# A change to a kernel

A Trainium2 kernel in raw Bass for eight cores. Each change is traced through the code before it is run; then its result is given, and at the end why.

## The inputs

From the reference program:

~~~python
D_MODEL = 1024
BATCH = 8
SEQ = 4096
DEPTH = 2
N_MIXERS = 2
D_FF = 2816
D_PLE = 256
CONV_WIDTH = 3
RET_HEADS = 4
RET_QK_DIM = D_MODEL // RET_HEADS
RET_V_DIM = 2 * RET_QK_DIM
RET_CHUNK = 128
ROPE_BASE = 10000.0
NORM_EPS = 1e-6
N_CONV_LAYERS = (DEPTH + N_MIXERS - 1) // N_MIXERS
N_RET_LAYERS = DEPTH // N_MIXERS
N_NORMS = 8
FFN1_PRE, FFN1_POST, MIX_PRE, MIX_POST, FFN2_PRE, FFN2_POST, PLE_PRE, PLE_POST = range(N_NORMS)
kernel_name = "hybrid_shortconv_retention_macaron"
def setup_inputs(seed: int = 0) -> dict:
    key = jax.random.key(seed)
    ks = jax.random.split(key, 16)
    f32 = jnp.float32
    def w(k, shape, fan_in):
        return jax.random.normal(k, shape, f32) * (fan_in ** -0.5)
    ret_in_width = 2 * RET_HEADS * RET_QK_DIM + 2 * RET_HEADS * RET_V_DIM
    return {
        "x": jax.random.normal(ks[0], (BATCH, SEQ, D_MODEL), f32),
        "p": jax.random.normal(ks[1], (DEPTH, BATCH, SEQ, D_PLE), f32),
        "norm_g": 1.0 + 0.05 * jax.random.normal(ks[2], (DEPTH, N_NORMS, D_MODEL), f32),
        "ffn1_w_gate": w(ks[3], (DEPTH, D_MODEL, D_FF), D_MODEL),
        "ffn1_w_up": w(ks[4], (DEPTH, D_MODEL, D_FF), D_MODEL),
        "ffn1_w_down": w(ks[5], (DEPTH, D_FF, D_MODEL), D_FF),
        "ffn2_w_gate": w(ks[6], (DEPTH, D_MODEL, D_FF), D_MODEL),
        "ffn2_w_up": w(ks[7], (DEPTH, D_MODEL, D_FF), D_MODEL),
        "ffn2_w_down": w(ks[8], (DEPTH, D_FF, D_MODEL), D_FF),
        "conv_w_in": w(ks[9], (N_CONV_LAYERS, D_MODEL, 3 * D_MODEL), D_MODEL),
        "conv_w": w(ks[10], (N_CONV_LAYERS, CONV_WIDTH, D_MODEL), CONV_WIDTH),
        "conv_w_out": w(ks[11], (N_CONV_LAYERS, D_MODEL, D_MODEL), D_MODEL),
        "ret_w_in": w(ks[12], (N_RET_LAYERS, D_MODEL, ret_in_width), D_MODEL),
        "ret_w_out": w(ks[13], (N_RET_LAYERS, RET_HEADS * RET_V_DIM, D_MODEL), RET_HEADS * RET_V_DIM),
        "ple_w_proj": w(ks[14], (DEPTH, D_PLE, D_MODEL), D_PLE),
        "ple_w_gate": w(ks[15], (DEPTH, D_MODEL, D_MODEL), D_MODEL),
    }
~~~

## The kernel

This version passes the check below. Parts that the changes do not touch are left out, as marked.

~~~python
import numpy as np
import concourse.bass as bass
import concourse.mybir as mybir
from concourse.bass_utils import run_bass_kernel_spmd
F32 = mybir.dt.float32
BF16 = mybir.dt.bfloat16
AF = mybir.ActivationFunctionType
ALU = mybir.AluOpType
P = 128
D = 1024
KC = D // P
DFF = 2816
FC = DFF // P
DPLE = 256
TT = 512
NB = TT // P
EPS = 1e-6
H = 4
DK = 256
DV = 512
CH = 128
N_CORES = 8
SEQ = 4096
NT = SEQ // TT
NBLK = SEQ // P
UNIT = 1024
SLOT = 2 * UNIT
FFN1_PRE, FFN1_POST, MIX_PRE, MIX_POST, FFN2_PRE, FFN2_POST, PLE_PRE, PLE_POST = range(8)
SUBS = [("ffn", 0, 1, FFN1_POST, (0, MIX_PRE)), ("conv", 0, 0, MIX_POST, (0, FFN2_PRE)),
# ... lines 30 to 32 left out
LAST = len(SUBS) - 1
STAGE_OF = (0, 2, 3, 5, 6, 8, 10, 12)
FIRST_LAG = 13
SHIFT = {0: 0, 2: 3, 4: 0, 6: 3}
def ffn_units(l, w):
    return [("gu", w, l, f, g) for f in range(FC) for g in (0, 1)]
def conv_units():
    return [("ci", m, j) for m in range(KC) for j in (1, 2, 0)] + [("co", m) for m in range(KC)]
def ple_units(l):
    return [("pg", l, k) for k in range(KC)] + [("pp", l, k) for k in range(2)]
def reta_units():
    out = []
    for h in range(H):
        out += [("rk", h, 0), ("rk", h, 1)] + [("rv", h, kp) for kp in range(4)]
        out += [("rq", h, 0), ("rq", h, 1)]
    return out
def retb_units():
    return [("rg", c) for c in range(4 * H)] + [("ro", c) for c in range(4 * H)]
CELL = 512
NCELL = 34 * 4
NLOAD = NCELL // 4
SETF = FC // 2
SET = 7
STAGE = 2
SCRA = 7
SCRB = 4
NPX = 5
NPAIR = NBLK // 2
def weight_plan():
    plan = []
    def w(stage, units):
        assert len(units) % 2 == 0
        plan.extend(("w", tuple(units[i:i + 2]), stage) for i in range(0, len(units), 2))
    def room(name, stage, cells):
        plan.append(("s", name, stage, cells))
    def ffn(i, l, k, stage):
        w(stage, ffn_units(l, k))
        room(("stg", i), stage + 1, STAGE * 8)
        room(("hid", i, 1), stage + 1, FC // 2)
        room(("hid", i, 0), stage + 1, FC // 2)
        plan.extend(("q", (i, j), stage + 1) for j in range(SETF))
        room(("hid", i, 2), stage + 1, FC // 2)
    def ple(l, stage):
        room(("px", l, 0), stage, 8)
        room(("p", l, 0), stage, 4)
        w(stage, ple_units(l))
        room(("px", l, 1), stage, 8)
        room(("p", l, 1), stage, 4)
        room(("px", l, 2), stage, 8)
        room(("px", l, 3), stage, 8)
        room(("p", l, 2), stage, 4)
        room(("px", l, 4), stage, 8)
        room(("p", l, 3), stage, 4)
# ... lines 86 to 97 left out
class Ring:
    def __init__(self):
# ... lines 100 to 105 left out
        for e in weight_plan():
# ... lines 107 to 111 left out
            for o in occupant[s:s + n]:
                if o is not None and o not in before:
                    before.append(o)
            ent = {"kind": e[0], "slot": s, "n": n, "left": len(e[1]) if e[0] == "w" else 1, "on": False,
                   "stage": e[2], "name": e[1], "before": before, "id": len(self.entries)}
            if e[0] == "w":
# ... lines 118 to 134 left out
def hid_buffer(p):
    return p % 3 if p < NPAIR - 2 else 0 if p == NPAIR - 2 else 2
def hid_before(p):
    return max(n for n in range(p) if hid_buffer(n) == hid_buffer(p))
def schedule(ring):
# ... lines 140 to 143 left out
    holder = [None]
    normed = [0] * (LAST + 2)
    def add(*s):
        steps.append(s)
        if s[0] == "tail":
            normed[s[1] + 1] += 1
# ... lines 150 to 171 left out
    def need_unit(u):
        ent = ring.unit[u][0] if u in ring.unit else ring.set[u] if u in ring.set else ring.room[u]
        while not ent["on"]:
            n = ring.next
            pump(1, None, True)
            assert ring.next > n, u
    def done(u):
        ent = ring.unit[u][0] if u in ring.unit else ring.set[u] if u in ring.set else ring.room[u]
        ent["left"] -= 1
    def later(n, *step):
        pend.append([n, step])
    def tile_pace(t):
        pace[0] = 0 if t == 0 else 1 if t == NT - 1 else 3
# ... lines 185 to 198 left out
    def flush():
        while pend:
            tick(False)
    def gate_up(i, l, w, t, f):
        for g in (0, 1):
            need_unit(("gu", w, l, f, g))
        add("gu", i, t, f)
        if t == NT - 1:
            for g in (0, 1):
                done(("gu", w, l, f, g))
    def ffn(i, l, w, nxt, after):
        for s in range(NT // 2):
# ... lines 211 to 213 left out
            for f in range(FC + lag):
# ... lines 215 to 248 left out
                if t + 2 == NT and 13 <= f < 21 and f % 2 == 1:
                    add("xl", "res", i, (f - 13) // 2)
                if t + 2 == NT and f == FC - 4:
                    need_unit(("hid", i, 0))
# ... lines 253 to 263 left out
        for p in range(NPAIR):
# ... lines 265 to 287 left out
            if 1 <= p < NPAIR - 1:
                for n in range(2):
                    add("xl", "res", i, 2 * p + 2 + n)
            for n in range(3, NPAIR):
                if hid_before(n) == p:
# ... lines 293 to 310 left out
    def conv(i, nxt):
        for t in range(NT):
# ... lines 313 to 320 left out
            for m in range(KC):
# ... lines 322 to 328 left out
                if m >= 3 and m < 7:
                    add("xl", "res", i, t * NB + m - 3)
                if t == 0 and m == KC - 1:
                    add("gain", 2 + 2 * i)
# ... lines 333 to 343 left out
    def ple(i, l, nxt):
        last = i == LAST
        add("xl", "res", i, 0)
        add("xl", "res", i, 1)
        for s in range(NBLK + 3):
            t, n = divmod(s, NB)
# ... lines 350 to 381 left out
            if s + 2 < NBLK:
                add("xl", "res", i, s + 2)
    def ret(i, nxt):
        def half(hd, g, j):
# ... lines 386 to 436 left out
        for t in range(NT):
            end = t == NT - 1
            tile_pace(t)
            for c in range(8 if t == 0 else 0, 4 * H):
# ... lines 441 to 446 left out
                if c >= 8 and c % 2 == 0:
                    add("xl", "res", i, t * NB + (c - 8) // 2)
            if t == 2:
                add("gain", 3 + 2 * i)
# ... lines 451 to 481 left out
    for i, (kind, l, w, npost, pre) in enumerate(SUBS):
# ... lines 483 to 485 left out
        after = SUBS[i + 1][0] if not last else None
        def nxt(i=i, after=after):
            if after in ("conv", "ret"):
                add("xn", i + 1, 0)
# ... lines 490 to 501 left out
def xn_buffer(i, tag):
    kind = SUBS[i][0]
    if kind == "ffn":
        return (tag + SHIFT[i]) % 4
    if kind == "conv":
        return tag % 2
    if kind == "ple":
        return 2 if tag == NT - 2 else 3
    return tag % 2 if tag < NT else 0
def hidden_buffer(t, f):
    return t % 2 * 2 + f // 2 % 2
class Tally(dict):
    def mark(self, key):
        self[key] = len(self) + 1
class Counts:
    def __init__(self, steps, ring):
        self.gu, self.dq, self.ci, self.co, self.pm = Tally(), Tally(), Tally(), Tally(), Tally()
        self.post, self.pre = Tally(), Tally()
# ... lines 520 to 522 left out
        self.rg, self.ro = Tally(), Tally()
        self.xb, self.xl_before, self.xout = {}, {}, {}
        self.xn = {}
        self.pair, self.freed = {}, []
        xbs, xouts, xns = [], [0] * 4, [0] * 4
        hids, hls = [0] * 4, [0] * 3
        def take(key, *frees):
            n = len(self.freed)
            self.pair[key] = n
            self.freed.append(frees)
        def store(i, bi):
            s = self.xb["res", i, bi][0]
            xouts[s] += 16
            self.xout[i, bi] = (s, xouts[s])
        for s in steps:
# ... lines 538 to 580 left out
            elif k == "pe":
                a, b = s[2] - 1, s[2] - 2
                if 0 <= a < NBLK:
                    self.post.mark((s[1], a))
                    store(s[1], a)
                if s[1] != LAST and 0 <= b < NBLK:
                    self.pre.mark((s[1] + 1, b))
            elif k == "post":
                self.post.mark(s[1:])
            elif k == "tail":
                store(*s[1:])
                if s[1] != LAST:
                    self.pre.mark((s[1] + 1, s[2]))
            elif k == "pre":
# ... lines 595 to 597 left out
            elif k == "xl":
                u = len(xbs)
                xbs.append(s[1:])
                self.xb[s[1:]] = (u % 4, 16 * (u // 4 + 1))
                self.xl_before[s[1:]] = xbs[u - 4] if u >= 4 else None
            elif k == "xn":
# ... lines 604 to 622 left out
    def before(self, key):
        n = self.pair[key]
        return self.freed[n - 4] if n >= 4 else self.first_freed[n]
# ... lines 626 to 647 left out
    def set_left(self, name):
        i, j = name
        return [("dqw", self.dqw[i, j])] if j < SETF - 1 else [("dm", 7 * self.dq[i, NPAIR - 1])]
    def left(self, o):
        if o["kind"] == "w":
            return [self.unit_left(u) for u in o["name"]]
        return self.set_left(o["name"]) if o["kind"] == "q" else self.room_left(o["name"])
# ... lines 655 to 668 left out
def sub_of(kind, l, w):
    return next(i for i, s in enumerate(SUBS) if s[0] == kind and s[1] == l and s[2] == w)
def build(T=SEQ):
    assert T == SEQ
    nc = bass.Bass("TRN2", target_bir_lowering=False, dynamic_dma_scratch_size=4096)
    ring = Ring()
    steps = schedule(ring)
    C = Counts(steps, ring)
    ENT = ring.entries
    def din(name, shape):
        return nc.dram_tensor(name, list(shape), F32, kind="ExternalInput").ap()
# ... lines 680 to 690 left out
    y_d = nc.dram_tensor("y", [T, D], F32, kind="ExternalOutput").ap()
    xs_d = nc.dram_tensor("xs", [T, D], F32, kind="Internal").ap()
    xn_d = nc.dram_tensor("xn", [T, D], BF16, kind="Internal").ap()
    hid_d = nc.dram_tensor("hid", [NT, 2, P, FC, 2 * P], BF16, kind="Internal").ap()
    os_d = nc.dram_tensor("os", [H, T, DV], BF16, kind="Internal").ap()
    cms = []
    def enter(cm):
        cms.append(cm)
        return cm.__enter__()
    def sbuf(name, shape, dt):
        return enter(nc.sbuf_tensor(name, [P] + list(shape), dt))
    xb = sbuf("xb", [4, D], F32)
    xo = sbuf("xo", [2, D], BF16)
    gr = sbuf("gr", [3, D], F32)
# ... lines 705 to 712 left out
    SCR_BYTES = 34 * 1024
# ... lines 714 to 716 left out
    psum = enter(nc.psum_tensor("ps", [P, 8, 512], F32))
    psum16 = psum.bitcast(BF16)
    def view(ap, shape):
        if len(shape) == 2:
            return ap.rearrange("p (a b) -> p a b", a=shape[0])
        if len(shape) == 3:
            return ap.rearrange("p (a b c) -> p a b c", a=shape[0], b=shape[1])
        return ap
    def scr_f32(off, *shape):
        n = int(np.prod(shape))
        return view(scr[:, off // 4:off // 4 + n], shape)
    def scr_b16(off, *shape):
        n = int(np.prod(shape))
        return view(scr[:, off // 4:off // 4 + n // 2].bitcast(BF16), shape)
    def room_f32(name, off, *shape):
        n = int(np.prod(shape))
        at = ring.room[name]["slot"] * CELL + off // 2
        return view(wring[:, at:at + 2 * n].bitcast(F32), shape)
    def room_b16(name, off, *shape):
        n = int(np.prod(shape))
        at = ring.room[name]["slot"] * CELL + off // 2
        return view(wring[:, at:at + n], shape)
    def unit(u):
        at = ring.unit[u][1]
        return wring[:, at:at + UNIT]
# ... lines 742 to 748 left out
    def summed(i, p, k):
        at = 2816 * k
        if SHIFT[i] == 0:
            at += 16384 * (p % 2)
        elif p % 2:
            at += 8192
        else:
            at = at + 24576 if k < 3 else 2816 * (k - 3)
        return scr_b16(at, SETF, P)
    stage = {i: [room_f32(("stg", i), 8192 * j, 2, 2, TT) for j in range(STAGE)] for i in (0, 2, 4, 6)}
    S5, S1, S2, S7, S6 = range(5)
    def weight_set(i, j):
        at = ring.set[i, j]["slot"] * CELL
        return view(wring[:, at:at + SET * CELL], (SET, CELL))
    W1, W2, W3, W4, W5, W6, W7 = range(7)
    CVO = 16384
    bvt = scr_b16(CVO, KC, TT)
    UW = TT + 2
# ... lines 767 to 772 left out
    px = {(l, t): room_b16(("px", l, t), 0, KC, TT) for l in range(2) for t in range(NPX)}
    tab = [xb[:, 2 * j:2 * j + 2].rearrange("p a b -> p (a b)") for j in range(2)]
    cst = [view(tab[j][:, 0:3 * TT], (3, TT)) for j in range(2)]
    mask = view(tab[0][:, 3 * TT:4 * TT], (H, P))
# ... lines 777 to 779 left out
    on = [gtmp[:, 2 + 2 * j:4 + 2 * j].rearrange("p a b -> p (a b)").bitcast(BF16).rearrange("p (n e) -> p n e", n=NB) for j in range(2)]
# ... lines 781 to 790 left out
    BS, BO, BP, BD = 0, 1, 3, 6
# ... lines 792 to 795 left out
    def proj_bank(u):
        return pro_bank[u] if u < 8 else BP + u % 3
    def pair_of(key):
        return 2 * (C.pair[key] % 4)
    def both(b):
        return psum[:, b:b + 2].rearrange("p a b -> p (a b)")
    S = {}
    for name in (
# ... lines 804 to 811 left out
        S[name] = enter(nc.semaphore("s_" + name))
    s_w = [enter(nc.semaphore("s_w%d" % j)) for j in range(NLOAD)]
    s_stg = [enter(nc.semaphore("s_stg%d" % j)) for j in range(STAGE)]
    s_hst = [enter(nc.semaphore("s_hst%d" % j)) for j in range(4)]
    s_hld = [enter(nc.semaphore("s_hld%d" % j)) for j in range(3)]
    s_xin = [enter(nc.semaphore("s_xin%d" % j)) for j in range(4)]
    s_xout = [enter(nc.semaphore("s_xout%d" % j)) for j in range(4)]
    s_xno = [enter(nc.semaphore("s_xno%d" % j)) for j in range(2)]
    s_xni = [enter(nc.semaphore("s_xni%d" % j)) for j in range(4)]
    s_p = [enter(nc.semaphore("s_p%d" % j)) for j in range(4)]
    s_px = [enter(nc.semaphore("s_px%d" % j)) for j in range(NPX)]
    s_gr = [enter(nc.semaphore("s_gr%d" % j)) for j in range(3)]
    s_ktm = [enter(nc.semaphore("s_ktm%d" % j)) for j in range(2)]
    s_cs = [enter(nc.semaphore("s_cs%d" % j)) for j in range(2)]
    def xn_stored(i, bi):
        n = C.pre[i, bi] - 1
        return n % 2, 16 * ((n - 2 * NB) // 2 + 1)
    def hidden_stored(eng, i, t):
        for f in (SETF - 2, SETF - 1):
            b, n = C.hidden[i, t, f]
            eng.wait_ge(s_hst[b], n)
    def tables_free(eng, j):
        for bi in range(NBLK - 4 + 2 * j, NBLK - 2 + 2 * j):
            b, n = C.xout[4, bi]
            eng.wait_ge(s_xout[b], n)
            eng.wait_ge(S["xo"], C.pre[5, bi])
    def gain_slot(j):
        return j % 3, 16 * (j // 3 + 1)
    def blk(ap, bi):
        return ap[bi * P:(bi + 1) * P, :]
    def tensor(pe):
        def landed(u):
            ent = ring.unit[u][0]
            pe.wait_ge(s_w[ent["sem"]], ent["landed"])
        def banks_free(key):
            for name, n in C.before(key):
                pe.wait_ge(S[name], n)
# ... lines 849 to 966 left out
        def projection_read(u):
            hd, r = divmod(u, 8)
            if hd == NT * H:
                pe.wait_ge(S["gy"], r + 1)
            elif r in (0, 4):
                pe.wait_ge(S["rc"], 2 * hd + r // 4 + 1)
            elif r in (1, 5):
                pe.wait_ge(S["k1"], 2 * hd + r // 4 + 1)
            else:
                pe.wait_ge(S["v"], 4 * hd + (r - 2 if r < 4 else r - 4) + 1)
        def project_bank():
            u = pj[0]
            pj[0] += 1
            bank = proj_bank(u)
            if u < 8:
                for name, n in C.freed[ret_pairs[bank // 2]]:
                    pe.wait_ge(S[name], n)
            else:
                projection_read(pro_bank.index(bank) if u < 11 else u - 3)
            return psum[:, bank]
# ... lines 987 to 1009 left out
        def gate_early(c):
            if c == 0:
                b, n = C.xn[5, NT]
                pe.wait_ge(s_xni[b], n)
            bank = project_bank()
            landed(("rg", c))
            wt = unit(("rg", c))
            for k in range(KC):
                ins = pe.matmul(bank, wt[:, k * P:(k + 1) * P], xn[0][:, k], start=k == 0, stop=k == KC - 1)
            ins.then_inc(S["pj"], 1)
        def next_half(c, j):
            hd, n = divmod(c, NB)
            if hd + 1 < NT * H:
                project(hd + 1, n, j)
            else:
                gate_early(2 * n + j)
# ... lines 1026 to 1109 left out
                ins.then_inc(S["tr"], 1)
            elif k == "gu":
                gate_up(*s[1:])
            elif k == "dq":
                down(*s[1:])
            elif k == "ci":
                conv_in(*s[1:])
            elif k == "co":
                conv_out(*s[1:])
            elif k == "pm":
                embed(*s[1:])
            elif k == "rp":
                project(0, *s[1:])
            elif k == "ra":
                scores(s[1])
            elif k == "rb":
                next_half(s[1], 0)
                retain(s[1])
            elif k == "rc":
                next_half(s[1], 1)
            elif k == "rg":
                gates(*s[1:])
            elif k == "ro":
                ret_out(*s[1:])
    def scalar(act):
        def pre_squares(r, slot):
            if r > 1:
                act.wait_ge(S["xsq"], r - 1)
            act.activation(junkx[:], xb[:, slot], AF.Square, scale=1.0 / 32.0,
                           accum_out=stat[:, 12 + r % 4:13 + r % 4]).then_inc(S["xsq"], 1)
        def down_squares(i, bi):
            q = C.post[i, bi]
            act.wait_ge(S["fix"], 4 * C.dq[i, bi // 2] - (0 if bi % 2 else 2))
            if q > 1:
                act.wait_ge(S["ysq"], q - 1)
            else:
                act.wait_ge(S["warm"], 1)
            act.activation(junky[:], both(pair_of(("dq", i, bi // 2, bi % 2))), AF.Square, scale=2.0 / 32.0,
                           accum_out=stat[:, q % 4:q % 4 + 1]).then_inc(S["ysq"], 1)
        def first_copy(m):
            act.wait_ge(S["tr"], m + 1)
            act.activation(xn[0][:, :, m * P:(m + 1) * P],
                           psum16[:, 2 * m].rearrange("p (k t) -> p k t", k=KC), AF.Copy).then_inc(S["fx"], 1)
        def scaled_out(c):
            hd, n = divmod(c, NB)
            if n == 0 and hd >= 2:
                act.wait_ge(S["oso%d" % (hd % 2)], 16 * (hd // 2))
            act.wait_ge(S["or"], c + 1)
            act.activation(on[hd % 2][:, n], psum[:, BO + n % 2], AF.Copy,
                           scale=stat[:, 28 + c % 2:29 + c % 2]).then_inc(S["on"], 1)
        def value(hd, n):
            u = 8 * hd + (n + 2 if n < 2 else n + 4)
            if u == 2:
                act.wait_ge(S["small"], 48)
            act.wait_ge(S["pj"], u + 1)
            act.activation(vt[hd % 2][:, n], psum[:, proj_bank(u)], AF.Copy, scale=dkh[:, hd % H:hd % H + 1]).then_inc(S["v"], 1)
        def half(c, j):
            hd, n = divmod(c, NB)
            if hd + 1 < NT * H:
                if n in (1, 3):
                    value(hd + 1, n - 1 + j)
            else:
                g = 2 * n + j
                u = 8 * NT * H + g
                act.wait_ge(S["pj"], u + 1)
                act.wait_ge(S["k0"], 2 * NT * H)
                if g >= 3:
                    act.wait_ge(S["gy"], g - 2)
                act.activation(sga[g % 3], psum[:, proj_bank(u)], AF.Silu).then_inc(S["gs"], 1)
        def store_hidden(i, t, f):
            b, n = C.hidden[i, t, f // 2]
            act.wait_ge(S["hh"], C.gu[i, t, f])
            act.dma_start(out=hid_d[t, :, :, f - 1:f + 1].rearrange("h p f t -> p h f t"), in_=hs[b]).then_inc(s_hst[b], 16)
        before = None
        for s in steps:
            k = s[0]
            if k == "first":
                n = s[1]
                if n == 0:
                    act.wait_ge(S["init"], 1)
                    act.activation(junky[:, 0:1], negh[:], AF.Square).then_inc(S["warm"], 1)
                act.wait_ge(s_xin[n], 16)
                pre_squares(n + 1, n)
                if n > 1:
                    first_copy(n - 2)
            elif k == "turn":
                act.wait_ge(S["tr"], NB + s[1] + 1)
                act.activation(xn[1][:, :, s[1] * P:(s[1] + 1) * P],
                               psum16[:, pair_of(s)].rearrange("p (k t) -> p k t", k=KC), AF.Copy).then_inc(S["fx"], 1)
            elif k == "fcopy":
                first_copy(NB - 2)
                first_copy(NB - 1)
            elif k == "pre":
                slot, n = C.xb["pre", 0, s[1]]
                act.wait_ge(s_xin[slot], n)
                pre_squares(C.pre[0, s[1]], slot)
            elif k == "gu":
                c = C.gu[s[1:]]
                b = pair_of(s)
                act.wait_ge(S["gate"], c)
                if c > 2:
                    act.wait_ge(S["hh"], c - 2)
                act.activation(sg[c % 2], psum[:, b], AF.Silu).then_inc(S["sg"], 1)
                if before is not None and before[2] % 2:
                    store_hidden(*before)
                before = s[1:]
            elif k == "sum":
                if s[2] == 1 and s[3] == 0:
                    store_hidden(*before)
                    before = None
            elif k == "cp":
                i, p, part = s[1:]
                q = C.dq[i, p]
                b0, b1 = pair_of(("dq", i, p, 0)), pair_of(("dq", i, p, 1))
                if part == 0:
                    if p == 0:
                        act.wait_ge(S["hh"], C.gu[i, NT - 1, FC - 1])
                        hidden_stored(act, i, NT - 2)
                        hidden_stored(act, i, NT - 1)
                    elif p > 1:
                        act.wait_ge(S["fix"], 4 * (q - 2))
                    act.wait_ge(S["dm"], 7 * (q - 1) + 1)
                    act.activation(m5[p % 2], psum[:, b0 + 1], AF.Copy).then_inc(S["dmc"], 1)
                elif part == 1:
                    act.wait_ge(S["dm"], 7 * (q - 1) + 2)
                    act.activation(m4[p % 2], psum[:, b1], AF.Copy).then_inc(S["dmc"], 1)
                else:
                    act.wait_ge(S["dm"], 7 * (q - 1) + 3)
                    act.activation(m1[p % 2], psum[:, b0], AF.Copy).then_inc(S["dmc"], 1)
            elif k == "fix":
                down_squares(s[1], 2 * s[2])
                down_squares(s[1], 2 * s[2] + 1)
            elif k == "post" and SUBS[s[1]][0] != "ffn":
                i, bi = s[1:]
                q = C.post[i, bi]
                t, n = divmod(bi, NB)
                kind = SUBS[i][0]
                if kind == "conv":
                    act.wait_ge(S["co"], C.co[i, t, n])
                    b = pair_of(("co", i, t, n))
                else:
                    act.wait_ge(S["ro"], C.ro[i, t, n])
                    b = pair_of(("ro", i, t, n))
                act.wait_ge(S["ysq"], q - 1)
                act.activation(junky[:], both(b), AF.Square, scale=1.0 / 32.0,
                               accum_out=stat[:, q % 4:q % 4 + 1]).then_inc(S["ysq"], 1)
            elif k == "tail":
                i, bi = s[1:]
                if i != LAST:
                    act.wait_ge(S["xsum"], C.post[i, bi])
                    pre_squares(C.pre[i + 1, bi], C.xb["res", i, bi][0])
            elif k == "ci":
                c = C.ci[s[1:]]
                m = s[3]
                b = pair_of(s)
                act.wait_ge(S["ci1"], c)
                if c > 2:
                    act.wait_ge(S["bv"], c - 2)
                act.activation(ct[c % 2], psum[:, b], AF.Copy).then_inc(S["cc"], 1)
                if c == 1:
                    act.wait_ge(S["small"], 48)
                act.wait_ge(S["cu"], c)
                act.activation(ct[c % 2], ub[c % 2][:, 2:TT + 2], AF.Copy, scale=cw[:, 16 + m:17 + m]).then_inc(S["cm"], 1)
            elif k == "pe":
                i, n = s[1:]
                a, b = n - 1, n - 2
                if 0 <= a < NBLK:
                    q = C.post[i, a]
                    act.wait_ge(S["e"], C.pm[i, a])
                    act.wait_ge(S["ysq"], q - 1)
                    act.activation(junky[:], eb[a % 3], AF.Square, scale=1.0 / 32.0,
                                   accum_out=stat[:, q % 4:q % 4 + 1]).then_inc(S["ysq"], 1)
                if n < NBLK:
                    act.wait_ge(S["pgm"], C.pm[i, n])
                    if n >= 3:
                        act.wait_ge(S["xsum"], C.post[i, n - 3])
                    act.activation(eb[n % 3], both(pair_of(("bg", i, n))), AF.Sigmoid).then_inc(S["sgm"], 1)
                if i != LAST and 0 <= b < NBLK:
                    act.wait_ge(S["xsum"], C.post[i, b])
                    pre_squares(C.pre[i + 1, b], C.xb["res", i, b][0])
            elif k == "rp":
                if s[1] in (1, 3):
                    value(0, s[1] - 1 + s[2])
            elif k == "ra":
                c = s[1]
                if c > 0:
                    scaled_out(c - 1)
            elif k == "rb":
                c = s[1]
                h = c // NB % H
                half(c, 0)
                act.wait_ge(S["in"], c + 1)
                if c > 0:
                    act.wait_ge(S["osq"], c)
                act.activation(junky[:, 0:DV], psum[:, BO + c % 2], AF.Square, scale=float(DV ** -0.5),
                               accum_out=stat[:, 24 + c % 2:25 + c % 2]).then_inc(S["osq"], 1)
                act.wait_ge(S["sup"], c + 1)
                act.activation(stb[h], sta[h], AF.Copy).then_inc(S["sb"], 1)
            elif k == "rc":
                half(s[1], 1)
            elif k == "rz":
                scaled_out(4 * NT * H - 1)
            elif k == "rg":
                t, c = s[1:]
                n = C.rg[t, c]
                act.wait_ge(S["rg"], n)
                act.wait_ge(S["gy"], 8 if n <= 4 else n + 4)
                if n == 1:
                    act.wait_ge(S["oso0"], 8 * NT * H)
                    act.wait_ge(S["oso1"], 8 * NT * H)
                act.activation(sgb[n % 4], psum[:, pair_of(("rg", t, c - c % 2)) + c % 2], AF.Silu).then_inc(S["gs"], 1)
    def vector(dve):
        def pre_scale(r, slot, gain):
            if 3 <= r <= 2 * NB + 2:
                dve.wait_ge(S["tr"], r - 2)
            elif r > 2 * NB + 2:
                dve.wait_ge(s_xno[(r - 1) % 2], 16 * ((r - 2 * NB - 3) // 2 + 1))
            gs, gn = gain_slot(gain)
            dve.wait_ge(s_gr[gs], gn)
            dve.wait_ge(S["xr"], r)
            dve.scalar_tensor_tensor(out=xo[:, (r - 1) % 2], in0=xb[:, slot], scalar=stat[:, 20 + r % 4:21 + r % 4],
                                     in1=gr[:, gs], op0=ALU.mult, op1=ALU.mult).then_inc(S["xo"], 1)
        def post(i, bi, y):
            q = C.post[i, bi]
            slot, landed = C.xb["res", i, bi]
            gs, gn = gain_slot(1 + 2 * i)
            dve.wait_ge(s_gr[gs], gn)
            dve.wait_ge(S["yr"], q)
            dve.scalar_tensor_tensor(out=y, in0=y, scalar=stat[:, 8 + q % 4:9 + q % 4], in1=gr[:, gs],
                                     op0=ALU.mult, op1=ALU.mult).then_inc(S["yn"], 1)
            dve.wait_ge(s_xin[slot], landed)
            dve.wait_ge(S["yn"], q)
            dve.tensor_tensor(out=xb[:, slot], in0=y, in1=xb[:, slot], op=ALU.add).then_inc(S["xsum"], 1)
        def turn_first(hd, g, j):
            t = hd // H
            u = 8 * hd + 2 * g
            n = 2 * hd + g // 2
            bank = psum[:, proj_bank(u)]
            cs = cst[t % 2]
            if j == 0:
                if hd % H == 0 and g == 0:
                    dve.wait_ge(s_cs[t % 2], 16 * (t // 2 + 1))
                dve.wait_ge(S["pj"], u + 1)
                if n > 0:
                    dve.wait_ge(S["k1"], n)
                dve.tensor_tensor(out=rb[0], in0=bank, in1=cs[:, 1], op=ALU.mult).then_inc(S["rb0"], 1)
            else:
                if n > 0:
                    dve.wait_ge(S["k0"], n)
                dve.tensor_tensor(out=rc, in0=bank, in1=cs[:, 0], op=ALU.mult).then_inc(S["rc"], 1)
        def turn_second(hd, g, j):
            t = hd // H
            u = 8 * hd + 2 * g + 1
            n = 2 * hd + g // 2
            bank = psum[:, proj_bank(u)]
            cs = cst[t % 2]
            dst = (kt if g == 0 else qt)[hd % 2]
            if j == 0:
                dve.wait_ge(S["pj"], u + 1)
                if n > 0:
                    dve.wait_ge(S["k0"], n)
                dve.tensor_tensor(out=rb[1], in0=bank, in1=cs[:, 2], op=ALU.mult).then_inc(S["rb1"], 1)
            else:
                dve.wait_ge(S["rb1"], n + 1)
                dve.tensor_tensor(out=bank, in0=bank, in1=cs[:, 0], op=ALU.mult).then_inc(S["rbk"], 1)
                dve.wait_ge(S["rbk"], n + 1)
                dve.tensor_tensor(out=dst[:, 1], in0=bank, in1=rb[0], op=ALU.add).then_inc(S["k1"], 1)
                dve.wait_ge(S["rc"], n + 1)
                dve.tensor_tensor(out=dst[:, 0], in0=rc, in1=rb[1], op=ALU.add).then_inc(S["k0"], 1)
        def gated_early(g):
            dve.wait_ge(S["gs"], g + 1)
            if g == 0:
                dve.wait_ge(S["ot"], 64)
            dve.tensor_tensor(out=yr[0][:, g], in0=sga[g % 3], in1=ot[:, g], op=ALU.mult).then_inc(S["gy"], 1)
        rot2 = [None]
        dve.memset(negh[:], -0.5).then_inc(S["init"], 1)
        for s in steps:
            k = s[0]
            if k == "first":
                pre_scale(s[1] + 1, s[1], 0)
            elif k == "pre":
                pre_scale(C.pre[0, s[1]], C.xb["pre", 0, s[1]][0], 0)
            elif k == "gu":
                c = C.gu[s[1:]]
                b = pair_of(s)
                i, t, f = s[1:]
                dve.wait_ge(S["up"], c)
                dve.wait_ge(S["sg"], c)
                if f % 2 == 0:
                    hb, hn = C.hidden[i, t, f // 2]
                    if hn > 16:
                        dve.wait_ge(s_hst[hb], hn - 16)
                dve.tensor_tensor(out=hs[hidden_buffer(t, f)][:, :, f % 2], in0=sg[c % 2].rearrange("p (h t) -> p h t", h=2),
                                  in1=psum[:, b + 1].rearrange("p (h t) -> p h t", h=2), op=ALU.mult).then_inc(S["hh"], 1)
            elif k == "sum":
                i, p, part = s[1:]
                h = hid[i, hid_buffer(p)]
                o = [summed(i, p, k) for k in range(5)]
                if part == 0:
                    dve.wait_ge(s_hld[hid_buffer(p)], C.hload[i, p])
                    if p == 0:
# ... lines 1411 to 1444 left out
            elif k == "tail":
                i, bi = s[1:]
                if i != LAST:
                    pre_scale(C.pre[i + 1, bi], C.xb["res", i, bi][0], 2 + 2 * i)
            elif k == "ci":
                i, t, m = s[1:]
# ... lines 1451 to 1476 left out
            elif k == "pe":
# ... lines 1478 to 1485 left out
                if 0 <= a < NBLK:
                    post(i, a, eb[a % 3])
                if i != LAST and 0 <= b < NBLK:
                    pre_scale(C.pre[i + 1, b], C.xb["res", i, b][0], 2 + 2 * i)
            elif k == "rp":
                g, j = s[1:]
# ... lines 1492 to 1498 left out
            elif k == "ra":
# ... lines 1500 to 1503 left out
                if c == 0:
                    dve.wait_ge(S["mask"], 16)
                    tables_free(dve, 1)
                dve.wait_ge(S["sk"], c + 1)
                dve.tensor_tensor(out=scm[c % 2], in0=psum[:, BS, 0:P], in1=mask[:, h], op=ALU.mult).then_inc(S["st"], 1)
# ... lines 1509 to 1545 left out
    def gpsimd(pool):
        def rsqrt(mean, total, out, add, done_sq, n, sq, added, powered):
            pool.wait_ge(S[done_sq], n)
            pool.tensor_scalar(out=stat[:, total:total + 1], in0=stat[:, mean:mean + 1], scalar1=add, scalar2=None,
                               op0=ALU.add).then_inc(S[added], 1)
            pool.wait_ge(S[added], n)
            pool.tensor_tensor(out=stat[:, out:out + 1], in0=stat[:, total:total + 1], in1=negh[:],
                               op=ALU.pow).then_inc(S[powered], 1)
        def post(i, bi):
            q = C.post[i, bi]
            eps = 4.0 * EPS if SUBS[i][0] == "ffn" else EPS
            rsqrt(q % 4, 4 + q % 4, 8 + q % 4, eps, "ysq", q, None, "ya", "yr")
        def pre(i, bi):
            r = C.pre[i, bi]
            rsqrt(12 + r % 4, 16 + r % 4, 20 + r % 4, EPS, "xsq", r, None, "xa", "xr")
        def load(ent, held):
# ... lines 1562 to 1568 left out
            for o in ent["before"]:
                for name, n in C.left(o):
                    pool.wait_ge(S[name], n)
            at = ent["slot"] * CELL
            pool.dma_start(out=wring[:, at:at + SLOT], in_=wp_d[ent["src"]]).then_inc(s_w[ent["sem"]], 16)
        def load_stage(i, j):
            n = ring.set[i, j]["src"]
            if j < STAGE:
                for o in ring.room["stg", i]["before"]:
                    for name, m in C.left(o):
                        pool.wait_ge(S[name], m)
            else:
                pool.wait_ge(S["qw"], SET * C.sets[i, j - STAGE])
            pool.dma_start(out=stage[i][j % STAGE].rearrange("p a b c -> p (a b c)"), in_=wq_d[n]).then_inc(s_stg[j % STAGE], 16)
# ... lines 1583 to 1603 left out
        def load_p(l, k):
            for o in ring.room["p", l, k]["before"]:
                for name, n in C.left(o):
                    pool.wait_ge(S[name], n)
            pool.dma_start(out=pall[l, k], in_=pt_d[l, :, :, k * D:(k + 1) * D]).then_inc(s_p[k], 16)
        pool.dma_start(out=ident[:], in_=c_ident).then_inc(S["id"], 16)
        pool.wait_ge(S["init"], 1)
        for s in steps:
# ... lines 1612 to 1634 left out
            elif k == "tail":
                if s[1] != LAST:
                    pre(s[1] + 1, s[2])
            elif k == "pe":
                i, n = s[1:]
                a, b = n - 1, n - 2
                if 0 <= a < NBLK:
                    post(i, a)
                if i != LAST and 0 <= b < NBLK:
                    pre(i + 1, b)
            elif k == "rb":
                c = s[1]
                h = c // NB % H
                if c == 0:
                    pool.wait_ge(S["small"], 48)
                pool.wait_ge(S["osq"], c + 1)
                pool.tensor_scalar(out=stat[:, 26 + c % 2:27 + c % 2], in0=stat[:, 24 + c % 2:25 + c % 2],
                                   scalar1=eq[:, h:h + 1], scalar2=None, op0=ALU.add).then_inc(S["oa"], 1)
                pool.wait_ge(S["oa"], c + 1)
                pool.tensor_tensor(out=stat[:, 28 + c % 2:29 + c % 2], in0=stat[:, 26 + c % 2:27 + c % 2], in1=negh[:],
                                   op=ALU.pow).then_inc(S["or"], 1)
    def sync(sp):
        def load_gain(j):
            l, n = (0, FFN1_PRE) if j == 0 else (SUBS[(j - 1) // 2][1], SUBS[(j - 1) // 2][3]) if j % 2 else SUBS[j // 2 - 1][4]
            gs, _ = gain_slot(j)
            if j >= 3:
                o = j - 3
                if o % 2:
                    sp.wait_ge(S["yn"], C.post[(o - 1) // 2, NBLK - 1])
                else:
                    sp.wait_ge(S["xo"], max(C.pre[o // 2, b] for b in range(NBLK)))
            sp.dma_start(out=gr[:, gs], in_=ng_d[l, n]).then_inc(s_gr[gs], 16)
        def load_x(kind, i, bi):
            slot, _ = C.xb[kind, i, bi]
            o = C.xl_before[kind, i, bi]
            if o is not None:
                if o[0] == "pre":
                    sp.wait_ge(S["xo"], C.pre[0, o[2]])
                else:
                    os_, on_ = C.xout[o[1], o[2]]
                    sp.wait_ge(s_xout[os_], on_)
                    if o[1] != LAST:
                        sp.wait_ge(S["xo"], C.pre[o[1] + 1, o[2]])
            if i > 0:
                fs, fn = C.xout[i - 1, bi]
                sp.wait_ge(s_xout[fs], fn)
            if i == 5 and bi < NB:
                for name, n in C.room_left("a"):
                    sp.wait_ge(S[name], n)
            sp.dma_start(out=xb[:, slot], in_=blk(x_d if i == 0 else xs_d, bi)).then_inc(s_xin[slot], 16)
        def stored(i, t):
            for bi in range(t * NB, (t + 1) * NB):
                s, n = xn_stored(i, bi)
                sp.wait_ge(s_xno[s], n)
        def load_xn(i, tag):
            kind = SUBS[i][0]
            b, _ = C.xn[i, tag]
            t = tag
            if kind == "ffn":
                before = SUBS[i - 1][0] if i > 0 else None
                if tag >= 4:
                    sp.wait_ge(S["up"], C.gu[i, tag - 4, FC - 1])
                elif before == "conv":
                    if tag == 0:
                        sp.wait_ge(S["dm"], 7 * C.dq[i - 2, NPAIR - 1])
                    elif tag < 3:
                        sp.wait_ge(S["ci0"], C.ci[i - 1, NT - 3 + tag, KC - 1])
                    else:
                        sp.wait_ge(S["co"], C.co[i - 1, NT - 1, NB - 1])
                elif before == "ple":
                    if tag < 2:
                        sp.wait_ge(S["dm"], 7 * C.dq[i - 2, NPAIR - 1])
                    else:
                        sp.wait_ge(S["pm"], C.pm[i - 1, (NT - 3 + tag) * NB - 1])
                elif before == "ret":
                    if tag < 2:
                        sp.wait_ge(S["rg"], C.rg[NT - 1 if tag else 0, 4 * H - 1])
                    else:
                        sp.wait_ge(S["ro"], C.ro[i - 1, NT - 1, NB - 1])
            elif kind == "conv":
                if tag > 1:
                    sp.wait_ge(S["ci0"], C.ci[i, tag - 2, KC - 1])
                else:
                    sp.wait_ge(S["dm"], 7 * C.dq[i - 1, NPAIR - 2])
            elif kind == "ple":
                if tag in (NT - 2, NT - 3):
                    sp.wait_ge(S["dm"], 7 * C.dq[i - 1, NPAIR - 1])
                else:
                    sp.wait_ge(S["pm"], C.pm[i, (NT - 2) * NB - 1])
            else:
                if tag < 2:
                    sp.wait_ge(S["dm"], 7 * C.dq[i - 1, NPAIR - 2])
                elif tag <= NT:
                    sp.wait_ge(S["pj"], 8 * H * (tag - 1))
                else:
                    sp.wait_ge(S["rg"], C.rg[tag - NT - 1, 4 * H - 1])
                t = tag if tag < NT else tag - NT
            stored(i, t)
            sp.dma_start_transpose(out=xn[b], in_=xn_d[t * TT:(t + 1) * TT, :]).then_inc(s_xni[b], 16)
        def load_px(l, t):
            room_free(("px", l, t))
            stored(sub_of("ple", l, 0), t)
            sp.dma_start_transpose(out=px[l, t], in_=xn_d[t * TT:(t + 1) * TT, :]).then_inc(s_px[t], 16)
        def room_free(name):
            for o in ring.room[name]["before"]:
                for w, n in C.left(o):
                    sp.wait_ge(S[w], n)
        def load_hidden(i, p):
            if p < 3:
                room_free(("hid", i, p))
            else:
                sp.wait_ge(S["dm"], 7 * C.dq[i, hid_before(p)] - 3)
                sp.wait_ge(S["hsum"], 5 * C.sums[i, hid_before(p)])
            hidden_stored(sp, i, p // 2)
            sp.dma_start(out=hid[i, hid_buffer(p)], in_=hid_d[p // 2, p % 2]).then_inc(s_hld[hid_buffer(p)], 16)
        def store_x(i, bi):
            slot, _ = C.xb["res", i, bi]
            sp.wait_ge(S["xsum"], C.post[i, bi])
            sp.dma_start(out=blk(y_d if i == LAST else xs_d, bi), in_=xb[:, slot]).then_inc(s_xout[slot], 16)
        def store_xn(i, bi):
            s, n = xn_stored(i, bi)
            sp.wait_ge(S["xo"], C.pre[i, bi])
            sp.dma_start(out=blk(xn_d, bi), in_=xo[:, s]).then_inc(s_xno[s], 16)
        def store_o(hd):
            t, h = divmod(hd, H)
            sp.wait_ge(S["on"], 4 * hd + 4)
            sp.dma_start(out=os_d[h, t * TT:(t + 1) * TT, :].rearrange("(n p) e -> p n e", p=P),
                         in_=on[hd % 2]).then_inc(S["oso%d" % (hd % 2)], 16)
        def turn_k(hd):
            sp.wait_ge(S["k0"], 2 * hd + 1)
            if hd == 0:
                room_free("a")
            if hd >= 2:
                sp.wait_ge(S["bd"], 4 * hd - 4)
            for dc in range(2):
                sp.dma_start_transpose(out=ktm[hd % 2][:, :, dc * P:(dc + 1) * P],
                                       in_=kt[hd % 2][:, dc]).then_inc(s_ktm[hd % 2], 16)
        for s in steps:
            k = s[0]
            if k == "gain":
                load_gain(s[1])
            elif k == "hold":
                sp.wait_ge(S["gate"], C.gu[0, 0, s[1]])
            elif k == "xl":
                load_x(*s[1:])
            elif k == "xn":
                load_xn(*s[1:])
            elif k == "px":
                load_px(*s[1:])
            elif k == "hl":
                load_hidden(*s[1:])
            elif k == "small":
                sp.dma_start(out=cw[:], in_=cw_d).then_inc(S["small"], 16)
                sp.dma_start(out=dkh[:], in_=c_dk).then_inc(S["small"], 16)
                sp.dma_start(out=eq[:], in_=c_eq).then_inc(S["small"], 16)
            elif k == "pre":
                if s[1] >= 2 * NB:
                    store_xn(0, s[1])
            elif k == "tail":
                store_x(*s[1:])
                if s[1] != LAST:
                    store_xn(s[1] + 1, s[2])
            elif k == "pe":
                i, n = s[1:]
                a, b = n - 1, n - 2
                if 0 <= a < NBLK:
                    store_x(i, a)
                if i != LAST and 0 <= b < NBLK:
                    store_xn(i + 1, b)
            elif k == "mask":
                tables_free(sp, 0)
                sp.dma_start(out=mask, in_=c_mask.rearrange("p (h i) -> p h i", h=H)).then_inc(S["mask"], 16)
            elif k == "cs":
                t = s[1]
                if t == 1:
                    tables_free(sp, 1)
                if t > 1:
                    sp.wait_ge(S["k0"], 2 * H * (t - 1))
                sp.dma_start(out=cst[t % 2], in_=c_cs[:, :, t * TT:(t + 1) * TT]).then_inc(s_cs[t % 2], 16)
            elif k == "ra":
                if s[1] % NB == 0 and s[1] > 0:
                    store_o(s[1] // NB - 1)
            elif k == "rp":
                if s[1:] == (0, 1):
                    turn_k(0)
            elif k == "rb":
                if s[1] % NB == 1 and s[1] // NB + 1 < NT * H:
                    turn_k(s[1] // NB + 1)
            elif k == "rz":
                store_o(NT * H - 1)
            elif k == "ot":
                t = s[1]
                if t == 0:
                    room_free("b")
                else:
                    sp.wait_ge(S["gy"], 16 * t)
                for h in range(H):
                    hd = t * H + h
                    sp.wait_ge(S["oso%d" % (hd % 2)], 16 * (hd // 2 + 1))
                    sp.dma_start_transpose(out=ot[:, 4 * h:4 * h + 4], in_=os_d[h, t * TT:(t + 1) * TT, :]).then_inc(S["ot"], 16)
        for slot in range(4):
            sp.wait_ge(s_xout[slot], max(n for (i, bi), (sl, n) in C.xout.items() if sl == slot))
    with nc.Block() as block:
        block.tensor(tensor)
        block.scalar(scalar)
        block.vector(vector)
        block.gpsimd(gpsimd)
        block.sync(sync)
    for cm in reversed(cms):
        cm.__exit__(None, None, None)
    return nc
def make_consts(T):
    f32 = np.float32
    gam = np.array([1.0 - 2.0 ** (-5 - h) for h in range(H)], dtype=np.float64)
    idx = np.arange(CH, dtype=np.float64)
    mask = np.zeros((P, H, P), dtype=f32)
    eq = np.zeros((P, H), dtype=f32)
    dk = np.zeros((P, H), dtype=f32)
    for h in range(H):
        m = np.where(idx[None, :] >= idx[:, None], gam[h] ** -float(CH), 0.0)
        mask[:, h, :] = m.astype(f32)
        eq[:, h] = (EPS / gam[h] ** (2.0 * (idx + 1.0))).astype(f32)
        dk[:, h] = (gam[h] ** (CH - 1.0 - idx) * (DK ** -0.5)).astype(f32)
    half = DK // 2
    inv_freq = (1.0 / (np.float32(10000.0) ** np.linspace(0.0, 1.0, half, dtype=f32))).astype(f32)
    pos = np.arange(T, dtype=f32)
    ang = (inv_freq[:, None] * pos[None, :]).astype(f32)
    cs = np.stack([np.cos(ang), np.sin(ang), -np.sin(ang)], axis=1).astype(f32)
    return {"c_ident": np.eye(P, dtype=f32), "c_mask": mask.reshape(P, H * P), "c_dk": dk, "c_eq": eq, "c_cs": cs}
def pack_weights(w):
    out = []
    def cols(m, c0, n):
        return m[:, c0:c0 + n].reshape(-1, P, n).transpose(1, 0, 2).reshape(P, -1)
    def one(u):
        k = u[0]
        if k == "gu":
            m = w["ffn%d_w_%s" % (u[1], "up" if u[4] else "gate")][u[2]]
            return cols(m, u[3] * P, P)
        if k == "ci":
            return cols(w["conv_w_in"][0], u[2] * D + u[1] * P, P)
        if k == "co":
            return w["conv_w_out"][0][u[1] * P:(u[1] + 1) * P]
        if k == "pg":
            return w["ple_w_gate"][u[1]][u[2] * P:(u[2] + 1) * P]
        if k == "pp":
            return w["ple_w_proj"][u[1]][u[2] * P:(u[2] + 1) * P]
        rin = w["ret_w_in"][0]
        if k == "rq":
            return cols(rin, u[1] * DK + u[2] * P, P)
        if k == "rk":
            return cols(rin, H * DK + u[1] * DK + u[2] * P, P)
        if k == "rv":
            m = rin[u[2] * 2 * P:(u[2] + 1) * 2 * P]
            return cols(m, 2 * H * DK + u[1] * DV, DV)
        if k == "rg":
            return cols(rin, 2 * H * DK + H * DV + u[1] * P, P)
        return w["ret_w_out"][0][u[1] * P:(u[1] + 1) * P]
    for e in weight_plan():
        if e[0] == "w":
            out.append(np.concatenate([one(u) for u in e[1]], axis=1))
    return np.ascontiguousarray(np.stack(out))
def pack_sets(w):
    out = []
    for l in range(2):
        for n in (1, 2):
            m = w["ffn%d_w_down" % n][l].reshape(2, SETF, P, D)
            out.append(m.transpose(1, 2, 0, 3).reshape(SETF, P, 2 * D))
    return np.ascontiguousarray(np.concatenate(out))
_WNAMES = ["ffn1_w_gate", "ffn1_w_up", "ffn1_w_down", "ffn2_w_gate", "ffn2_w_up", "ffn2_w_down",
           "conv_w_in", "conv_w_out", "ret_w_in", "ret_w_out", "ple_w_proj", "ple_w_gate"]
def in_maps_of(inputs, T, cores):
    f32 = np.float32
    shared = make_consts(T)
    weights = {k: np.asarray(inputs[k], dtype=f32) for k in _WNAMES}
    shared["wpk"] = pack_weights(weights)
    shared["wqk"] = pack_sets(weights)
    shared["norm_g"] = np.ascontiguousarray(np.repeat(np.asarray(inputs["norm_g"], dtype=f32)[:, :, None, :], P, axis=2))
    cw = np.asarray(inputs["conv_w"], dtype=f32)[0]
    shared["cw"] = np.ascontiguousarray(cw.reshape(3 * KC, P).T)
    x = np.asarray(inputs["x"], dtype=f32)
    p = np.asarray(inputs["p"], dtype=f32)
    maps = []
    for c in range(cores):
        m = dict(shared)
        m["x"] = np.ascontiguousarray(x[c][:T])
        m["pt"] = np.ascontiguousarray(p[:, c, :T].transpose(0, 2, 1).reshape(2, 2, P, T).transpose(0, 2, 1, 3))
        maps.append(m)
    return maps
def kernel(**inputs):
    nc = build(SEQ)
    res = run_bass_kernel_spmd(nc, in_maps_of(inputs, SEQ, N_CORES), core_ids=list(range(N_CORES)), trace=False)
    out = np.stack([np.asarray(r["y"]) for r in res.results], axis=0)
    return out.astype(np.float32)
~~~

## The check

Each version is built for the chip and then run in the instruction-level simulator with its race detector on. The run must end, and the outputs must be finite and agree with the reference within bounds. A version can fail by a data race, a semaphore race, a deadlock, NaN or inf, wrong values, a read of memory that it has not written, or a refusal by the build. The simulator fills memory that was never written with NaN and refuses most reads of bytes that still belong to an earlier tile.

## Change 1, to the kernel above

~~~diff
--- before.py
+++ after.py
@@ -1257,7 +1257,9 @@
                 i, bi = s[1:]
                 if i != LAST:
                     act.wait_ge(S["xsum"], C.post[i, bi])
-                    pre_squares(C.pre[i + 1, bi], C.xb["res", i, bi][0])
+                    slot = C.xb["res", i, bi][0]
+                    act.dma_start(out=blk(xs_d, bi), in_=xb[:, slot]).then_inc(s_xout[slot], 16)
+                    pre_squares(C.pre[i + 1, bi], slot)
             elif k == "ci":
                 c = C.ci[s[1:]]
                 m = s[3]
@@ -1791,9 +1793,7 @@
                 if s[1] >= 2 * NB:
                     store_xn(0, s[1])
             elif k == "tail":
-                store_x(*s[1:])
-                if s[1] != LAST:
-                    store_xn(s[1] + 1, s[2])
+                store_xn(s[1] + 1, s[2])
             elif k == "pe":
                 i, n = s[1:]
                 a, b = n - 1, n - 2
~~~

### Trace

1. Hunks.
   - Hunk 1, `scalar`, step `tail`: after the `xsum` wait, ACT starts a DMA from `xb[:, slot]` to `blk(xs_d, bi)`, adding 16 to `s_xout[slot]`. `pre_squares` follows on the same slot.
   - Hunk 2, `sync`, step `tail`: `store_x` goes, with its wait `sp.wait_ge(S["xsum"], C.post[i, bi])` and its store. `store_xn(s[1] + 1, s[2])` loses its LAST guard.

2. Does any `tail` step carry LAST, so that its store vanishes or `C.pre[8, ..]` is looked up? STAGE_OF has eight entries, so LAST is 7. SHIFT and `stage` name 0, 2, 4 and 6 as ffn, 5 is the retention, and `load_xn` treats ple as a predecessor of an ffn. Subs 3 and 7 are thus ple, whose per-block work is `pe`: its branches call `store_x` and test `i != LAST`. The bodies of `ple` and SUBS are partly left out, but `store_x` in `pe` covers the last sub's output through `y_d if i == LAST`. So a `tail` is from 0, 1, 2, 4, 5 or 6, and `xs_d` is the right target.

3. Names and operands. `slot`, `blk`, `xs_d` and `s_xout` are all bound in `build` before `scalar`, or locally in the branch. `slot` in the `pre` branch is reassigned before each use. Both DMA sides are F32 with 128 rows of 1024, so there is no cast; ACT is a hardware descriptor issuer and already issues `store_hidden`. Legal.

4. Is the data final when ACT's DMA reads it? DVE's `post` ends with the add into `xb[:, slot]` and `.then_inc(S["xsum"], 1)`, and ACT waits `act.wait_ge(S["xsum"], C.post[i, bi])` just above the DMA. `pre_squares` and DVE's `pre_scale` only read that slot beside it.

5. Can the slot be refilled while the ACT store still reads? The next user of a slot is four loads later. Sub 0, block 4 in the slot of block 0: `load_x` takes o = ("res",0,0) and waits `s_xout[os_] >= on_` and `S["xo"] >= C.pre[1, 0]`. The first covers the DMA, the second the engine readers. The same lines hold for a middle block 16, and for block 31 of sub 4, whose slot next becomes a table: `tables_free` waits C.xout[4, 28..31] and the matching `xo`.

6. Two engines now raise `s_xout[slot]`: ACT for tails, SP for `pe`. Can a wait for value n be met by another store's increments, as the Trainium skill's DMA page warns for two DMAs in flight on one semaphore? Take slot 0, values 16 then 32. The second store needs `xsum`, which needs `s_xin[slot]` of the new load, and that load waited for `s_xout` at 16. At the 2-to-3 and 3-to-4 sub boundaries the load between has the same wait, whichever engine stores. One store per slot is in flight, and `store()` in Counts still counts in step order.

7. DRAM `xs_d`. The load of sub i, block bi waits `C.xout[i - 1, bi]`, so it reads after the ACT store lands, never by queue order. The store of sub i over the same rows follows `xsum`, which follows `s_xin` of that load. Write after write is chained through that load as well.

8. The removed SP wait on `xsum`: what leaned on it? `store_xn` waits `S["xo"] >= C.pre[i, bi]`; `xo` follows `xr`, then `xsq`, which ACT raises in `pre_squares` after the `xsum` wait. The order is still implied. `load_gain` has its own `yn` and `xo` waits; `load_hidden` and `load_xn` name their own.

9. Can SP now wait on an ACT store that ACT cannot reach? At an `xl` for block 4, SP waits for the store of block 0's `tail`. Already SP's `store_xn` in that tail waited on `xo`, which depends on ACT's `pre_squares` of the same step. ACT reaches the new DMA just before that instruction, needing only the `xsum` wait it had. No new edge closes a cycle. DVE's `tables_free(dve, 1)` at `ra`, c = 0, also waits on tails that stand earlier in the step order.

10. End of run: SP's last loop waits the maximum of each `s_xout`. Per slot the final stores are sub 7's from SP, and every ACT store precedes them through step 6.

11. Weighing. No fault was found. The riskiest access is the ACT DMA reading `xb[:, slot]` while the slot awaits its refill; `sp.wait_ge(s_xout[os_], on_)` closes it. Left-out lines of `schedule` leave small doubt. The version is expected to pass.

Verdict before the run: it passes the check (chance of passing: 92 in 100).

### Result

The version failed with a data race.

~~~text
RaceCondition: Single-core race (core 0)
WRITE(xb) without proper synchronization with prior op READ(xb) that updates s_xout0 to 640, but this WRITE only waited on s_xout0 >= 624. Both are SDMA packets (numbered per (queue, engine) ring, over the whole run, in the order their producers registered them): prior is packets on HWDGE queue of Activation (qActDynamicHW) engines 0,1,2,3,4,5,6,7,8,9,10,11,12,13,14,15 (#388 on engine 0); current is packets on HWDGE queue of SP (qSPDynamicHW) engines 0,1,2,3,4,5,6,7,8,9,10,11,12,13,14,15 (#507 on engine 0): different DMA queues, and nothing but a waited semaphore orders packets across queues.  [cut]
Prior Instruction I-32301 : ACT DMACopy out=[dt.float32@xs_set+3670016:[[1024, 128], [1, 1024]]] in=[dt.float32@xb_set:[[4096, 128], [1, 1024]]] queue=qActDynamicHW mode=Copy oob_is_err=True cce_op=AluOpType.bypass single_packet=False ant_dge_precooked=True  update:S[s_xout0]+=16
Current Instruction I-49992 :  SP DMACopy out=[dt.float32@xb_set:[[4096, 128], [512, 3], [1, 512]]] in=[dt.float32@c_cs_set:[[4096, 384], [1, 1], [1, 512]]] queue=qSPDynamicHW mode=Copy oob_is_err=True cce_op=AluOpType.bypass single_packet=False ant_dge_precooked=False  update:S[s_cs0]+=16
~~~

## Trying a fix

The prior operation is ACT's new store: offset 3670016 is 3584 rows of 1024, block 28, and five subs of eight stores per slot make 40 times 16 = 640, so it is sub 4's tail. The current one is SP's `cs` load for t = 0 into `tab[0]`, slots 0 and 1. `cs` calls `tables_free` only for t == 1; SP's last count, 624, belongs to block 24, waited for before block 28 was loaded. Step 0's load likely precedes `mask`. Formerly `store_x` read on SP's own rings, where a later packet's write follows an earlier packet's read. Hunk 1's `act.dma_start` removed that order. The repair must await blocks 28 and 29, both under the table. `cs` is the place; `mask`, t == 1 and `load_x` already wait. The message is cut.

~~~diff
--- before.py
+++ after.py
@@ -1807,6 +1807,6 @@
             elif k == "cs":
                 t = s[1]
-                if t == 1:
-                    tables_free(sp, 1)
+                if t < 2:
+                    tables_free(sp, t)
                 if t > 1:
                     sp.wait_ge(S["k0"], 2 * H * (t - 1))
~~~

For t = 0 SP now waits for the stores of blocks 28 and 29 and their `xo` counts, which covers both slots that the table overwrites; t = 1 keeps its waits. No count changes. A deadlock would need this `cs` step to stand before those tails, but the old ring order could protect it only after them. The remaining risk is another left-out use of the SP ring order; every other printed refill of `xb` waits on `s_xout`. Chance of passing: 90 in 100.

The patched version passed the check.

The two runs bear out that the store of block 28, in slot 0, needed a wait; they do not test the wait for block 29, in slot 1, alone, and the patched version was not run on a chip. The patch cures the race and keeps the ACT store. The table load gives up queueing behind unfinished stores. "likely precedes `mask`" guessed at left-out lines, but the count 624 bears it out. "every other printed refill of `xb` waits on `s_xout`" is false: `cs` at t > 1 waits on `k0`.

## Why change 1 failed

A later packet's write comes after an earlier packet's read only within one ring, that is one queue of one DMA engine. In the passing kernel SP's own store stood ahead of the table load on SP's queue, and the checker accepted that order. On ACT's queue the store has no such tie, and only a waited semaphore can order the load.

A chip could be harmed: the Trainium skill's DMA page names the completion semaphore as the ordering a kernel author has between DMAs, and here the load did not wait for it, so block 28 could be stored with cosines or sines in it. That damage was not run.

The trace in hindsight. Step 5 is false for blocks 28 and 29, though its own example, block 31, is covered by the call at t = 1: "whose slot next becomes a table: `tables_free` waits C.xout[4, 28..31] and the matching `xo`". It took the calls under `mask` and at t = 1 to cover every table load, and missed that `cs` at t = 0 has none.

The printed `cst` is a view of `tab`, and `tab` is a view of `xb`, so the unguarded write was visible. The step order of `cs` and `mask` is left out, but DVE needs `s_cs` at the first head's turn and `mask` only at `ra`, c = 0, which points to `cs` first.

Step 8 asked what leaned on the removed `xsum` wait, but not what leaned on the removed store's place in SP's queue. Step 11's "No fault was found" and its claim that `sp.wait_ge(s_xout[os_], on_)` "closes it" fail with step 5: that line guards refills by `xl`, not by tables.

To carry over. When a DMA moves to another engine's queue, list every later DMA on the old queue that writes the same bytes, views under other names included, and check that a wait, its own or an earlier one that it follows, puts it after the moved DMA's completion. If the moved DMA writes, check in the same way that it still comes after the earlier reads of those bytes on the old queue.
